# A change to a kernel

A Trainium2 kernel in Tile. Each change is traced through the code before it is run; then its result is given, and at the end why.

## The inputs

From the reference program:

~~~python
D_MODEL = 1024
BATCH = 1
SEQ = 1024
DEPTH = 1
GRID_W = 64
Q_BLOCK = 128
ROPE_THETA = 10000.0
EPS = 1e-6
MLA_HEADS = 8
MLA_NOPE_DIM = 64
MLA_ROPE_DIM = 32
MLA_V_DIM = 64
Q_LORA_RANK = 256
KV_LORA_RANK = 128
GQA_HEADS = 8
GQA_KV_HEADS = 2
GQA_HEAD_DIM = 64
IN_COLS = (Q_LORA_RANK, KV_LORA_RANK, MLA_ROPE_DIM,
           GQA_HEADS * GQA_HEAD_DIM, GQA_KV_HEADS * GQA_HEAD_DIM, GQA_KV_HEADS * GQA_HEAD_DIM)
D_IN = sum(IN_COLS)
MLA_OUT = MLA_HEADS * MLA_V_DIM
GQA_OUT = GQA_HEADS * GQA_HEAD_DIM
D_MIX = MLA_OUT + GQA_OUT
D_FF = 2816
N_MOD = 9
kernel_name = "hybrid_mla_gqa_macaron_adaln_encoder"
_drawn_inputs = setup_inputs
def setup_inputs(seed: int = 0) -> dict:
    key = jax.random.key(seed)
    ks = jax.random.split(key, 24)
    D, L = D_MODEL, DEPTH
    def w(k, shape, fan_in, mult=1.0):
        return jax.random.normal(k, shape, jnp.float32) * (fan_in ** -0.5) * mult
    def gain(k, shape):
        return 1.0 + 0.02 * jax.random.normal(k, shape, jnp.float32)
    return {
        "x": jax.random.normal(ks[0], (BATCH, SEQ, D), jnp.float32),
        "c": jax.random.normal(ks[1], (BATCH, D), jnp.float32),
        "w_ada": w(ks[2], (L, D, N_MOD * D), D, 0.5),
        "b_ada": 0.02 * jax.random.normal(ks[3], (L, N_MOD * D), jnp.float32),
        "g_ffn1": gain(ks[4], (L, D)),
        "w1_gu": w(ks[5], (L, D, 2 * D_FF), D),
        "w1_down": w(ks[6], (L, D_FF, D), D_FF),
        "g_mix": gain(ks[7], (L, D)),
        "w_in": w(ks[8], (L, D, D_IN), D),
        "g_q_lat": gain(ks[9], (L, Q_LORA_RANK)),
        "w_uq": w(ks[10], (L, Q_LORA_RANK, MLA_HEADS * (MLA_NOPE_DIM + MLA_ROPE_DIM)), Q_LORA_RANK),
        "g_kv_lat": gain(ks[11], (L, KV_LORA_RANK)),
        "w_ukv": w(ks[12], (L, KV_LORA_RANK, MLA_HEADS * (MLA_NOPE_DIM + MLA_V_DIM)), KV_LORA_RANK),
        "g_qhead": gain(ks[13], (L, GQA_HEAD_DIM)),
        "g_khead": gain(ks[14], (L, GQA_HEAD_DIM)),
        "g_out_mla": gain(ks[15], (L, MLA_OUT)),
        "g_out_gqa": gain(ks[16], (L, GQA_OUT)),
        "w_out": w(ks[17], (L, D_MIX, D), D_MIX),
        "g_ffn2": gain(ks[18], (L, D)),
        "w2_gu": w(ks[19], (L, D, 2 * D_FF), D),
        "w2_down": w(ks[20], (L, D_FF, D), D_FF),
        "g_final": gain(ks[21], (D,)),
    }
def setup_inputs(seed=0):
    import zlib
    import numpy as np
    out = dict(_drawn_inputs(seed))
    spreads = {}
    factors = {'g_ffn1': 8.0,
     'g_mix': 8.0,
     'g_q_lat': 8.0,
     'g_kv_lat': 8.0,
     'g_qhead': 8.0,
     'g_khead': 8.0,
     'g_out_mla': 64.0,
     'g_out_gqa': 64.0,
     'g_ffn2': 22.379,
     'g_final': 7.561}
    for name, (base, spread) in spreads.items():
        noise = np.random.default_rng([zlib.crc32(name.encode()), seed]).standard_normal(out[name].shape)
        drawn = base * np.exp(spread * noise) if base else spread * noise
        out[name] = __import__('jax').numpy.asarray(drawn.astype(out[name].dtype))
    for name, factor in factors.items():
        out[name] = (out[name] * factor).astype(out[name].dtype)
    return out
~~~

## The kernel

This version passes the check below. Parts that the changes do not touch are left out, as marked.

~~~python
from contextlib import ExitStack
import numpy as np
import concourse.bass as bass
import concourse.tile as tile
from concourse import mybir
from concourse.masks import make_identity
from concourse._compat import with_exitstack
F32 = mybir.dt.float32
BF16 = mybir.dt.bfloat16
F32R = mybir.dt.float32r
AF = mybir.ActivationFunctionType
ALU = mybir.AluOpType
# ... lines 13 to 15 left out
P = 128
D = 1024
S = 1024
KT = D // P
NT = S // P
FF = 2816
NF = FF // P
H = 8
EPS = 1e-6
RING = 9
# ... lines 26 to 32 stand in the diff
    return ap.bitcast(F32)
class Stream:
    def __init__(self, nc, rawp, ring):
        self.nc, self.ring = nc, ring
        self.raw_pools = {"raw": (lambda: rawp.tile([P, 2048], F32, tag="raw", name="raw"), RAWB)}
        self.raw_live = {}
        self.specs, self.where = [], {}
        self.n_dma = self.i = self.j = 0
        self.live = self.freed = 0
        self.hold = self.hold_step = 10 ** 6
        self.raws, self.units = {}, {}
    def add(self, src, steps, raw="raw"):
        for st in steps:
            if isinstance(st, tuple):
                self.where[st[0]] = len(self.specs)
        self.specs.append((src, steps, raw))
    def _dma_ahead(self):
        while self.n_dma < min(self.hold, len(self.specs)):
            srcs, _, kind = self.specs[self.n_dma]
# ... lines 52 to 54 left out
            alloc, bufs = self.raw_pools[kind]
            if self.raw_live.get(kind, 0) + need > bufs:
                return
            for src in srcs if many else [srcs]:
                if isinstance(src, tuple):
                    self.nc.sync.dma_start(src[0](), src[1])
                    continue
                raw = alloc()
                n = 1
                for d in src.shape[1:]:
                    n *= d
                dst = raw[:, 0:n]
                if len(src.shape) == 3:
                    dst = dst.rearrange("p (a b) -> p a b", a=src.shape[1])
                self.nc.sync.dma_start(dst, src)
                raws.append(raw[:, 0:n])
# ... lines 71 to 73 left out
    def split(self, key, ap):
        nc, n = self.nc, ap.shape[1]
        hi = self.ring.tile([P, 512], F32R, tag="uh", name="uh")
        lo = self.ring.tile([P, 512], F32R, tag="ul", name="ul")
        nc.scalar.copy(hi[:, 0:n], ap)
        nc.vector.tensor_tensor(lo[:, 0:n], ap, f32(hi[:, 0:n]), op=ALU.subtract)
        self.units[key] = (hi, lo)
        self.live += 1
    def _step(self):
        self._dma_ahead()
        src, steps, kind = self.specs[self.i]
        assert self.n_dma > self.i
        raw = self.raws[self.i]
        st = steps[self.j]
        if isinstance(st, tuple):
            key, sl, fn = st
            self.split(key, fn(raw) if fn else raw[:, sl])
        else:
            st(raw)
        self.j += 1
        if self.j == len(steps):
            self.raw_live[kind] -= len(raw) if isinstance(src, list) else 1
# ... lines 96 to 100 left out
    def pump(self, n=2):
        while n and self.i < min(self.hold_step, len(self.specs)):
            if self._next_is_block() and self.live >= RING:
                break
            self._step()
            n -= 1
        self.live -= self.freed
        self.freed = 0
# ... lines 109 to 117 left out
    def upto(self, i):
        while self.i < i:
            assert not (self._next_is_block() and self.live >= RING)
            self._step()
# ... lines 122 to 125 left out
class Background:
    def __init__(self):
        self.gens = []
    def spawn(self, gen):
        self.gens.append(gen)
        return gen
    def step(self):
        for g in list(self.gens):
            if next(g, self) is self:
                self.gens.remove(g)
    def finish(self, *which):
        while any(g in self.gens for g in which) if which else self.gens:
            self.step()
@with_exitstack
def encoder_layer(ctx: ExitStack, tc: tile.TileContext, a: dict, out: bass.AP):
    nc = tc.nc
    const = ctx.enter_context(tc.tile_pool(name="const", bufs=1))
    ring = ctx.enter_context(tc.tile_pool(name="ring", bufs=RING))
    rawp = ctx.enter_context(tc.tile_pool(name="rawp", bufs=RAWB))
    tmp = ctx.enter_context(tc.tile_pool(name="tmp", bufs=6))
    sm = ctx.enter_context(tc.tile_pool(name="sm", bufs=4))
    sp = ctx.enter_context(tc.tile_pool(name="sp", bufs=4))
    dram = ctx.enter_context(tc.tile_pool(name="dram", bufs=1, space=DRAM))
    st = Stream(nc, rawp, ring)
    st.raw_pools["graw"] = (lambda: t2("graw"), 2)
    bg = Background()
    def tick(n=2):
        bg.step()
        st.pump(n)
        ada_ticks[0] += 1
        if ada_ticks[0] % 2 == 0:
            ada.pump(1)
    t4pool = {}
    def t4(name, dt=F32):
        pool, bufs = t4pool["p"]
        return pool.tile([P, 1024], dt, tag="t4", name=name, bufs=bufs)
# ... lines 162 to 169 left out
    def inv_rms(ss, dims, r):
        v = small(ss.shape[1], "v")
        if isinstance(dims, int):
            nc.vector.tensor_scalar(v, ss, 1.0 / dims, EPS, op0=ALU.mult, op1=ALU.add)
        else:
            for i, d in enumerate(dims):
                nc.vector.tensor_scalar(v[:, i:i + 1], ss[:, i:i + 1], 1.0 / d, EPS, op0=ALU.mult, op1=ALU.add)
# ... lines 177 to 180 left out
    ones = const.tile([P, P], F32, name="ones")
    nc.vector.memset(ones, 1.0)
# ... lines 183 to 186 left out
    cact = const.tile([P, KT], F32, name="cact")
    xd = dram.tile([S, D], F32, name="xd")
    xd2 = dram.tile([S, D], F32, name="xd2")
    g_d = {nm: dram.tile([P, NF // 2, 512], F32, name=f"g_{nm}") for nm in ("A11", "A12", "A22", "S1", "S2", "S3", "S4")}
    ge_d = dram.tile([NE // 2, P, 512], F32, name="ge_d")
# ... lines 192 to 197 left out
    kg_d = dram.tile([2, P, S], F32, name="kg_d")
    v_d = dram.tile([H, P, NT, P], F32, name="v_d")
    vg_d = dram.tile([2, P, NT, P], F32, name="vg_d")
    modA = [const.tile([P, KT], F32, name=f"modA{i}") for i in range(3)]
    modB = [const.tile([P, KT], F32, name=f"modB{i}") for i in range(3)]
# ... lines 203 to 208 stand in the diff
    def use_banks(kinds):
        banks.update(kinds=kinds, n=0, pair=None)
    def ps2():
        return p2p.tile([P, 1024], F32, tag="ps2", name="ps2")
    def ps1():
        if banks["pair"] is not None:
            p = banks["pair"][:, 512:1024]
            banks["pair"] = None
            return p
        kind = banks["kinds"][banks["n"] % len(banks["kinds"])]
        banks["n"] += 1
        if kind[0] == "2":
            p = ps2()
            if kind == "2":
                banks["pair"] = p
            return p[:, 0:512]
        return (p0p if kind == "0" else p1p).tile([P, 512], F32, tag="ps1", name="ps1")
    use_banks(ALL_BANKS)
# ... lines 227 to 230 left out
    def ada_use(blk, kt):
        def use(raw):
            if kt == 0:
                if accs:
                    bg.finish()
                accs[blk] = t4("acc")
                nc.gpsimd.memset(accs[blk], 0.0)
                nc.sync.dma_start(accs[blk][0:1, :], a["b_ada"][blk:blk + 1, :])
            acc = accs[blk]
            nc.vector.scalar_tensor_tensor(out=acc, in0=raw, scalar=cact[:, kt:kt + 1], in1=acc,
                                           op0=ALU.mult, op1=ALU.add)
            if kt == KT - 1:
                bg.spawn(ada_done[blk]())
        return use
    for blk in (2, 4, 3, 5, 7, 6, 8):
        for kt in range(KT):
            ada.add(a["w_ada"][kt * P:(kt + 1) * P, blk * D:(blk + 1) * D], [ada_use(blk, kt)])
    def mod_cols(blk, i, gcol=None):
        yield
        acc = accs.pop(blk)
        p = ps1()
        for m in range(KT):
            nc.tensor.matmul(p[:, m:m + 1], acc[:, m * P:(m + 1) * P], ones[:, 0:1], start=True, stop=True)
        yield
        if gcol is None:
            nc.vector.tensor_copy(modB[i], p[:, 0:KT])
        else:
            nc.vector.scalar_tensor_tensor(out=modA[i], in0=p[:, 0:KT], scalar=1.0,
                                           in1=cols[:, gcol:gcol + KT], op0=ALU.add, op1=ALU.mult)
    def mod_gate(blk, scale, dst):
        yield
        acc = accs.pop(blk)
        for n in range(2):
            ns = slice(n * 512, (n + 1) * 512)
            p = ps1()
            nc.tensor.matmul(p, ones, acc[:, ns], start=True, stop=True)
# ... lines 267 to 275 left out
    def norm_gen(t, xt, i, hTh=None, hTl=None, hf=None):
        ss = small(1, "ss")
        sumsq(xt, ss)
        yield
        r = small(1, "r")
        inv_rms(ss, D, r)
        yield
        xn = t4("xn")
        nc.vector.tensor_scalar(xn, xt, r, None, op0=ALU.mult)
        yield
        c, q = divmod(t, 4)
        qs = slice(q * P, (q + 1) * P)
        p = [ps1().rearrange("p (k q) -> p k q", k=4) for half in range(2)]
        for k in range(KT):
            nc.tensor.transpose(out=p[k // 4][:, k % 4, :], in_=xn[:, k * P:(k + 1) * P], identity=ident)
        h = hf[c][:, :, qs] if hf else t4("h").rearrange("p (k q) -> p k q", k=KT)
        for k in range(KT):
            nc.scalar.activation(h[:, k, :], p[k // 4][:, k % 4, :], AF.Identity,
                                 scale=modA[i][:, k:k + 1], bias=modB[i][:, k:k + 1])
        if hf:
            return
        yield
# ... lines 298 to 300 left out
        nc.vector.tensor_tensor(dl, h, f32(dh), op=ALU.subtract)
    def alloc_hT(pool):
        hTh = [pool.tile([P, KT, 512], F32R, tag=f"hTh{c}", name=f"hTh{c}") for c in range(2)]
        hTl = [pool.tile([P, KT, 512], F32R, tag=f"hTl{c}", name=f"hTl{c}") for c in range(2)]
        return hTh, hTl
    def gated_add(x, p, gate):
        y = t2("gy")[:, 0:x.shape[1]]
        nc.vector.tensor_tensor(y, p, gate, op=ALU.mult)
        nc.vector.tensor_tensor(x, x, y, op=ALU.add)
    def bcast_row(pool, src, name):
        r = pool.tile([P, src.shape[0]], F32, name=name, bufs=1)
# ... lines 312 to 322 stand in the diff
                tmps[nm] = sp.tile([P, 512], F32, tag="S", name="S")
                get = lambda v: tmps[v] if isinstance(v, str) else raw[:, A[v]]
                eng.tensor_tensor(tmps[nm], get(x), get(y), op=op)
            return f
        def blk(nm, v):
            if isinstance(v, str):
                return ((i, u, nm), None, lambda raw: tmps[v])
            return ((i, u, nm), A[v], None)
        direct = not early
        steps = [comb("S1", nc.gpsimd, 2, 3, ALU.add), comb("S3", nc.gpsimd, 0, 2, ALU.subtract)]
        if direct:
            steps.append(blk("A11", 0))
        steps += [comb("S2", nc.vector, "S1", 0, ALU.subtract), blk("S2", "S2")]
        if direct:
            steps.append(blk("A12", 1))
        steps += [blk("S1", "S1"), blk("S3", "S3"), comb("S4", nc.vector, 1, "S2", ALU.subtract), blk("S4", "S4"),
                  blk("A22", 3)]
        return [(src, steps)]
    gtp = {}
    class GateUp:
        def __init__(self, i):
            self.i, self.Bh, self.Bl = i, {}, {}
            self.c1, self.s, self.bank, self.g = {}, {}, {}, {}
        def alloc(self, pool, names):
            for k2 in range(2):
                for nm in names:
                    h = pool.tile([P, 2, 512], F32R, name=f"{nm}h{k2}")
                    l = pool.tile([P, 2, 512], F32R, name=f"{nm}l{k2}")
                    for e in range(2):
                        self.Bh[nm, 2 * k2 + e] = h[:, e, :]
                        self.Bl[nm, 2 * k2 + e] = l[:, e, :]
# ... lines 354 to 370 stand in the diff
                ks = slice(kk * P, (kk + 1) * P)
                f, l = start and kk == 0, stop and kk == 3
                bh, bl = self.Bh[bn, kk], self.Bl[bn, kk]
                nc.tensor.matmul(p, wh[:, ks], bh, start=f, stop=False, skip_group_check=True)
                nc.tensor.matmul(p, wh[:, ks], bl, start=False, stop=False, skip_group_check=True)
                nc.tensor.matmul(p, wl[:, ks], bh, start=False, stop=l, skip_group_check=True)
            if kks[-1] == 3:
                st.release((self.i, u, wn))
        def keep_p1(self, u):
            self.c1[u] = t2("c1")
            nc.scalar.copy(self.c1[u], self.bank[u])
        def post(self, u, i, c, p, add=None):
            fp, ab = divmod(u, 2)
            if ab == 0:
                s = self.s[fp, i, c] = gtp["s"]()
                if add is not None:
                    nc.vector.tensor_tensor(s, p, add, op=ALU.add)
                nc.scalar.activation(s, p if add is None else s, AF.Silu)
            else:
                s = self.s.pop((fp, i, c))
                g = gtp["g"]()
                if add is not None:
                    nc.vector.tensor_tensor(g, p, add, op=ALU.add)
                nc.vector.tensor_tensor(g, p if add is None else g, s, op=ALU.mult)
                self.g[G_NAME[i, c]] = g
                self.g_out(fp, G_NAME[i, c])
        def g_out(self, fp, nm):
            g = self.g
            def put(nm):
                (nc.sync if nm[0] == "A" else nc.gpsimd).dma_start(g_d[nm][:, fp, :], g[nm])
# ... lines 401 to 404 left out
            if nm != "A21":
                put(nm)
            if nm == "A11":
                comb("S3", "A11", "A21", ALU.subtract)
            if nm == "A22":
                comb("S1", "A21", "A22", ALU.add, "A21")
                comb("S2", "S1", "A11", ALU.subtract, "A11")
                comb("S4", "A12", "S2", ALU.subtract, "A12")
        def early(self, prepare):
# ... lines 414 to 421 stand in the diff
                    for u in (u0, u0 + 1):
                        nm = ("A11", "B11") if qq < 2 else ("A12", "B21")
                        k0 = 2 * (qq % 2)
                        self.prod(self.bank[u], u, *nm, (k0, k0 + 1), qq < 2, True)
                        if qq == 1:
                            self.keep_p1(u)
                    bg.step()
                    st.pump(1)
            for u in range(NE):
                self.post(u, 0, 0, self.bank[u])
# ... lines 432 to 437 stand in the diff
            for u in range(NU):
                early = u < NE
                if early and u % 2:
                    self.g["A21"] = gtp["g"]()
                    nc.sync.dma_start(self.g["A21"], ge_d[u // 2])
                if not early:
                    self.bank[u] = ps1()
                    self.prod(self.bank[u], u, "A11", "B11", K4, True, True)
                    self.keep_p1(u)
                    tick()
                c1 = self.c1.pop(u)
                b = ps1()
                self.prod(b, u, "S2", "T2", K4, True, True)
                u2 = t2("U2")
                nc.vector.tensor_tensor(u2, b, c1, op=ALU.add)
                tick()
                if not early:
                    self.prod(self.bank[u], u, "A12", "B21", K4, False, True)
                    self.post(u, 0, 0, self.bank[u])
                    tick()
                self.prod(b, u, "S1", "T1", K4, False, True)
                u4 = t2("U4")
                nc.vector.tensor_tensor(u4, b, c1, op=ALU.add)
                tick()
                c = ps1()
                self.prod(c, u, "S3", "T3", K4, True, True)
                self.post(u, 1, 1, c, u4)
                tick()
                self.prod(b, u, "S4", "B22", K4, False, True)
                self.post(u, 0, 1, b, c1)
                tick()
                self.prod(c, u, "A22", "T4", K4, False, True)
                self.post(u, 1, 0, c, u2)
                del self.bank[u]
                tick()
    def gu_specs(i):
        for u in range(NU):
            for src, steps in unit_specs(i, u, "rest" if u < NE else None):
                st.add(src, steps)
    KP = NF // 2
    CH = ((0, 4), (4, 8), (8, KP))
    DOWN = (("A11", "B11"), ("A12", "B21"), ("S2", "T2"), ("S3", "T3"), ("S1", "T1"), ("A22", "T4"), ("S4", "B22"))
# ... lines 480 to 483 left out
    def down_specs(i):
        for j, (an, bn) in enumerate(DOWN):
            for n, (k0, k1) in enumerate(CH):
# ... lines 487 to 493 left out
                steps = []
                for k in range(k0, k1):
                    sl = slice((k - k0) * 512, (k - k0 + 1) * 512)
                    def add(o, x, y, eng, op=ALU.subtract, k=k):
                        def f(raw):
                            at = lambda q: wq_at(q, k, k + 1)
                            if o is None:
                                wq["t"] = sp.tile([P, 512], F32, tag="S", name="S")
                            eng.tensor_tensor(wq["t"] if o is None else at(o), at(x), at(y), op=op)
                        return f
# ... lines 504 to 507 left out
                    if bn == "T1":
                        steps.append(add(None, 3, 0, nc.vector))
                    steps.append(((i, an, k), None, lambda raw, sl=sl: raw[0][:, sl]))
                    if bn == "T1":
                        steps.append(((i, bn, k), None, lambda raw: wq["t"]))
                    else:
                        q = {"B11": 0, "T2": 0, "T3": 1, "B21": 2, "T4": 2, "B22": 3}[bn]
                        steps.append(((i, bn, k), None, lambda raw, q=q, k=k: wq_at(q, k, k + 1)))
                st.add(srcs, steps)
# ... lines 517 to 522 left out
    def down(i, x, gate, finish, before=None):
        acc = {}
        def mms(s, tt, j, k, start, stop):
# ... lines 526 to 528 left out
            tsl = slice(tt * P, (tt + 1) * P)
            p = acc[s][tt]
            nc.tensor.matmul(p, gh[:, tsl], wh, start=start, stop=False, skip_group_check=True)
            nc.tensor.matmul(p, gh[:, tsl], wl, start=False, stop=False, skip_group_check=True)
            nc.tensor.matmul(p, gl[:, tsl], wh, start=False, stop=stop, skip_group_check=True)
        def drain(p, c, half, last):
            for tt in range(4):
                if tt:
                    yield
                t = 4 * c + tt
                ns = slice(half * 512, (half + 1) * 512)
                gated_add(x[t][:, ns], p[tt], gate[:, ns])
                if last:
                    finish(t)
        for j, (c, half) in enumerate(((1, 0), (1, 0), (0, 0), (0, 1), (0, 1), (0, 0), (1, 1))):
            s = j % 2
            if j == 0:
                use_banks(ALL_BANKS)
                acc[0] = [ps1() for tt in range(4)]
                acc[1] = [ps1() for tt in range(4)]
            if j == 6:
                use_banks(PAIRS)
# ... lines 551 to 554 left out
            for k in range(nk):
                for tt in range(4):
                    mms(s, tt, j, k, start and k == 0, k == KP - 1)
                st.release((i, DOWN[j][0], k), (i, DOWN[j][1], k))
                tick(6)
            if j < 6:
                bg.spawn(drain(acc[s], c, half, j == 5))
        for tt in range(4):
            for k in range(nk, KP):
                mms(0, tt, 6, k, False, k == KP - 1)
            t = 4 + tt
            gated_add(x[t][:, 512:1024], acc[0][tt], gate[:, 512:1024])
            finish(t)
            if tt == 3:
                use_banks(ALL_BANKS)
                for k in range(nk, KP):
                    st.release((i, DOWN[6][0], k), (i, DOWN[6][1], k))
            tick(6)
# ... lines 573 to 586 stand in the diff
        for j in range(2):
# ... lines 588 to 596 stand in the diff
    down_specs(1)
    def units(nm, r, n):
        per = 512 // n
        tot = a[r].shape[1] // n
        st.add(a[r], [((nm, k // per), slice(k * n, min(k + per, tot) * n), None) for k in range(0, tot, per)])
    units("b", "w_in_b", 256)
    for j in range(2):
        st.add(a["w_in_c"][j], [(("c", 4 * j + k), slice(k * 512, (k + 1) * 512), None) for k in range(4)])
    for j in range(2):
        st.add(a["w_in_a"][j], [(("a", 4 * j + k), slice(k * 416, (k + 1) * 416), None) for k in range(4)])
    st.add(a["w_uq_p"], [(("up", 0), slice(0, 512), None)])
    st.add(a["w_uk_uq"], [((nm, k), slice(o, o + 512), None)
                          for nm, k, o in (("uk", 0, 0), ("un", 0, 1024), ("un", 1, 1536), ("uk", 1, 512))])
    hold_o = len(st.specs)
    for c in range(2):
# ... lines 612 to 620 stand in the diff
    down_specs(2)
    T_NAMES = ("B22", "T1", "T2", "T3", "T4")
    G_NAME = {(0, 0): "A21", (1, 0): "A22", (0, 1): "A11", (1, 1): "A12"}
    def gu_pools(es):
        gp = es.enter_context(tc.tile_pool(name="gp", bufs=1))
# ... lines 626 to 629 left out
    rs = ExitStack()
    R1 = rs.enter_context(tc.tile_pool(name="R1", bufs=1, side="right"))
    ffn = GateUp(1)
    ffn.alloc(R1, ("B11", "B21"))
    ss_ = ExitStack()
    hs_ = ExitStack()
# ... lines 636 to 642 stand in the diff
        for t in ts:
            nc.sync.dma_start(x[t], a["x"][t * P:(t + 1) * P, :])
    def start_gen(t):
        ss = small(1, "ss")
        sumsq(x[t], ss)
        yield
        r = small(1, "r")
        inv_rms(ss, D, r)
        yield
        xn = t4("xn")
        nc.vector.tensor_scalar(xn, x[t], r, None, op0=ALU.mult)
        yield
        c, q = divmod(t, 4)
        for half in range(2):
            p = ps1().rearrange("p (k q) -> p k q", k=4)
# ... lines 658 to 660 left out
            nc.scalar.copy(hf[c][:, half * 4:half * 4 + 4, q * P:(q + 1) * P], p)
    rows = t2("rows")[0:NROW, 0:P]
    nc.scalar.dma_start(rows, a["rows"])
    x_loads(range(4))
    pc = ps1()
    nc.tensor.transpose(out=pc[:, 0:NROW], in_=rows, identity=ident[0:NROW, 0:NROW])
# ... lines 667 to 705 stand in the diff
        nc.vector.tensor_copy(modB[0][:, ks], p[:, 0:2])
        nc.vector.scalar_tensor_tensor(out=modA[0][:, ks], in0=p[:, 2:4], scalar=1.0,
                                       in1=cols[:, C_GF1 + 2 * q:C_GF1 + 2 * q + 2], op0=ALU.add, op1=ALU.mult)
# ... lines 709 to 725 stand in the diff
    hs_.close()
    gs = ExitStack()
    gup = gu_pools(gs)
    ada.raw_pools["raw"] = (lambda: gup.tile([P, D], F32, tag="ada", name="ada", bufs=2), 2)
    ada.hold = ada.hold_step = 10 ** 6
    st.hold, st.hold_step = hold_d1 + 2, hold_d1
    ffn.run()
    while ada.i < len(ada.specs):
        ada.pump(1)
    bg.finish()
    gs.close()
    rs.close()
    ds_ = ExitStack()
    dp = ds_.enter_context(tc.tile_pool(name="dp", bufs=1))
    t4pool["p"] = (dp, 4)
    def hT_pools(es, side):
        return [es[c].enter_context(tc.tile_pool(name=f"hT{c}", bufs=2, side=side)) for c in range(2)]
    def hT_tile(hp, dt=F32R):
        return hp.tile([P, KT * 512], dt, tag="hT", name="hT")
    hs = [ExitStack(), ExitStack()]
    hps = hT_pools(hs, "right")
    qs_ = ExitStack()
    qp_ = qs_.enter_context(tc.tile_pool(name="wq", bufs=1, side="right"))
    wq_start(1, lambda c: hT_tile(hps[c], F32), qp_)
    x = [dp.tile([P, D], F32, name=f"x{t}") for t in range(NT)]
    st.hold = st.hold_step = hold_o
# ... lines 752 to 758 left out
    def hT_alloc():
        for l in (hTh, hTl):
            l.append(hT_tile(hps[len(l)]).rearrange("p (k q) -> p k q", k=KT))
    norms = {}
    def finish1(t):
# ... lines 764 to 766 left out
        norms[t] = bg.spawn(norm_gen(t, x[t], 1, hTh, hTl))
    down(1, x, gate, finish1, lambda j: x_load(range(4)) if j == 1 else None)
    qs_.close()
    zs1 = ExitStack()
    zp1 = zs1.enter_context(tc.tile_pool(name="zp1", bufs=1, side="right"))
    VG = zp1.tile([P, 2, NT, P], F32R, name="VG")
    kgraw = zp1.tile([P, NT, P], F32, name="kgraw")
    def in_proj(t, nm, n, last=None):
        c, q = divmod(t, 4)
        qs = slice(q * P, (q + 1) * P)
        p = ps1()
        per = 512 // n
        for k in range(KT):
            uh, ul = st.get((nm, k // per))
            ks = slice((k % per) * n, (k % per + 1) * n)
            mm3(p[:, 0:n], hTh[c][:, k, qs], hTl[c][:, k, qs], uh[:, ks], ul[:, ks], k == 0, k == KT - 1)
# ... lines 783 to 785 left out
    for t in range(NT):
        bg.finish(norms[t])
# ... lines 788 to 807 left out
    for nm, w in (("ct", 64), ("st", 64), ("cp", 32), ("sp", 32)):
# ... lines 809 to 844 left out
        for hf in range(2):
            nc.vector.tensor_tensor(wv[:, :, :, hf, :], sv[:, :, :, 1 - hf, :], tv[:, :, :, hf, :], op=ALU.mult)
        pr = t2("rpr")[:, 0:n * w].rearrange("p (h w) -> p h w", h=n)
        nc.vector.tensor_tensor(pr, src, ctab, op=ALU.mult)
# ... lines 849 to 876 left out
        hi = sp.tile([P, 512], F32R, tag="S", name="sph")
        lo = sp.tile([P, 512], F32R, tag="S", name="spl")
# ... lines 879 to 976 left out
            qp_st[0] = rawp.tile([P, 2048], F32R, tag="raw", name="qp").rearrange("p (s j c) -> p s j c", s=2, j=2)
# ... lines 978 to 984 left out
    def q_pe(t):
# ... lines 986 to 988 left out
        for k in range(2):
            ws = slice(k * 256, (k + 1) * 256)
# ... lines 991 to 997 left out
        vt = rawp.tile([P, 2048], F32R, tag="raw", name="vt")[:, 0:1024].rearrange("p (h e) -> p h e", h=H)
# ... lines 999 to 1045 left out
    def at_pool(name, bufs=1):
        return ats.enter_context(tc.tile_pool(name=name, bufs=bufs, side="right"))
# ... lines 1048 to 1098 left out
        po = p1p.tile([P, 512], F32, tag="ps1", name="po")
# ... lines 1100 to 1105 left out
    def o_out(g):
        gr = groups.pop(g)
        hd = heads[g // 4]
        pr = p1p.tile([P, 512], F32, tag="ps1", name="pr")
# ... lines 1110 to 1116 left out
        nc.vector.tensor_tensor(oall[g % 4 // 2][:, hd.cb, t0:t0 + 2, hd.hcol:hd.hcol + 64], osum,
                                rl.unsqueeze(2).broadcast_to([P, 2, 64]), op=ALU.mult)
    ap_ = at_pool("ap", 2)
    php.append(at_pool("ph0"))
    zs.close()
    kvp.append(at_pool("kv1"))
    php.append(at_pool("ph1"))
    use_banks(SINGLES)
# ... lines 1125 to 1128 left out
    for s in range(NQ + LAG + 3):
# ... lines 1130 to 1135 left out
        if 0 <= b < NQ:
# ... lines 1137 to 1145 left out
            es = slice(e * P, (e + 1) * P)
            pts = []
            for n in range(2):
                pt = ps1().rearrange("p (k q) -> p k q", k=4)
# ... lines 1150 to 1158 left out
        if 0 <= b < NQ:
            for n in range(2):
                nsl = slice(4 * n, 4 * n + 4)
                nc.vector.tensor_tensor(gr.pl[:, nsl, es], pts[n], f32(gr.ph[:, nsl, es]), op=ALU.subtract)
# ... lines 1163 to 1168 left out
        if s % 2 == 0 or s < FS:
            fill_step()
        if s % 2 or s < FS:
            bg.step()
        st.pump(1)
    assert not groups and not fill
    ats.close()
    ls_.close()
    use_banks(SIX)
    ws = ExitStack()
# ... lines 1179 to 1185 stand in the diff
    gout = t4w.tile([P, D], F32, name="gout", bufs=1)
    nc.sync.dma_start(gout, a["g_out"].partition_broadcast(P))
    gout = gout.rearrange("p (j w) -> p j w", j=8)
    def xw_load(t):
        x[t] = xwp.tile([P, D], F32, tag="xw", name="xw")
        nc.sync.dma_start(x[t], xd[t * P:(t + 1) * P, :])
    def o_gen(t):
        c, tt = divmod(t, 4)
        ss = small(2, "sso")
        junk = t2("junko")
        for n in range(2):
            nc.scalar.activation(junk.rearrange("p (j w) -> p j w", j=4), oall[c][:, 4 * n:4 * n + 4, tt, :], AF.Square,
                                 accum_out=ss[:, n:n + 1])
        yield
        r = small(2, "ro")
        inv_rms(ss, 512, r)
        yield
        on = t4("on").rearrange("p (j w) -> p j w", j=8)
        for n in range(2):
            nsl = slice(4 * n, 4 * n + 4)
# ... lines 1206 to 1213 stand in the diff
                nc.tensor.transpose(out=p[:, k, :], in_=on[:, 4 * n + k, :], identity=ident)
            nsl = slice(4 * n, 4 * n + 4)
# ... lines 1216 to 1225 stand in the diff
    for c in range(2):
        for n in range(4):
            nsl = slice(n * 256, (n + 1) * 256)
            for tt in range(4):
                t = 4 * c + tt
                bg.finish(ogens[t])
                p = ps1()
                for k in range(KT):
                    js = slice((k % 2) * 256, (k % 2 + 1) * 256)
                    uh, ul = st.get(("o", c, n, k // 2))
# ... lines 1236 to 1243 stand in the diff
                    if c == 1 and tt == 0:
                        hf[1] = hT_tile(hps[0], F32).rearrange("p (k q) -> p k q", k=KT)
                    nc.sync.dma_start(xd2[t * P:(t + 1) * P, :], x[t])
                    norms[t] = bg.spawn(norm_gen(t, x[t], 2, hf=hf))
                if tt == 3:
                    st.release(*[("o", c, n, j) for j in range(4)])
# ... lines 1250 to 1275 stand in the diff
    st.hold, st.hold_step = hold_d2 + 2, hold_d2
    ffn.run()
    gs.close()
    rs.close()
    fs = ExitStack()
    hps2 = hT_pools([fs, fs], "left")
    wq_start(2, lambda c: hT_tile(hps2[c], F32), fs.enter_context(tc.tile_pool(name="wq3", bufs=1)))
    dp = fs.enter_context(tc.tile_pool(name="dp2", bufs=1))
    t4pool["p"] = (dp, 3)
    x = [dp.tile([P, D], F32, name=f"z{t}") for t in range(NT)]
    st.hold = st.hold_step = 10 ** 6
# ... lines 1287 to 1297 left out
    def final_gen(t):
        ss = small(1, "ss")
        sumsq(x[t], ss)
        yield
        r = small(1, "r")
        inv_rms(ss, D, r)
        yield
        y = t4("yo")
        nc.vector.scalar_tensor_tensor(out=y, in0=x[t], scalar=r, in1=gfin, op0=ALU.mult, op1=ALU.mult)
        nc.sync.dma_start(out[t * P:(t + 1) * P, :], y)
    down(2, x, gate, lambda t: bg.spawn(final_gen(t)), before2)
    bg.finish()
    fs.close()
def _layout(inp):
# ... lines 1312 to 1316 left out
    o["b_ada01"] = b.transpose(1, 0, 2).reshape(4, 512)
    w = g["w_ada"][0].reshape(2, 4, P, 9, D)[:, :, :, 0:2].reshape(2, 4, P, 2, 4, 256)
    o["w_ada01"] = w.transpose(4, 0, 2, 1, 3, 5).reshape(4, 2, P, 2048)
    for k in ("g_qhead", "g_khead", "g_final"):
        o[k] = g[k].reshape(-1)
    for i in "12":
        w = g[f"w{i}_gu"][0].reshape(2, 4, P, 2, NF // 2, 2, P)
        o[f"w{i}_gu"] = w.transpose(4, 3, 2, 5, 0, 1, 6).reshape(NF // 2, 2, P, 2048)
# ... lines 1325 to 1338 left out
    w = g["w_out"][0].reshape(KT, P, 4, 256)
    o["w_out_r"] = w.transpose(2, 1, 0, 3).reshape(4, P, 2048)
    for cn, sn, dim in (("ct", "st", 64), ("cp", "sp", 32)):
# ... lines 1342 to 1348 left out
        for pos in (row, col):
            ang = (pos[:, None] * inv[None, :]).astype(np.float32)
            cc, s_ = np.cos(ang), np.sin(ang)
            cs += [cc, cc]
            sn_ += [-s_, s_]
        for nm, tb in ((cn, cs), (sn, sn_)):
# ... lines 1355 to 1370 left out
~~~

## The check

Each version is built for the chip and then run in the instruction-level simulator with its race detector on. The run must end, and the outputs must be finite and agree with the reference within bounds. A version can fail by a data race, a semaphore race, a deadlock, NaN or inf, wrong values, a read of memory that it has not written, or a refusal by the build. The simulator fills memory that was never written with NaN and refuses most reads of bytes that still belong to an earlier tile. Tile gives a tile its slot at its first write; tiles of one tag take their slots in the order in which the code first writes them, while other ready work may be reordered; a deadlock over slots is found when the kernel is built.

## Change 1, to the kernel above

~~~diff
--- before.py
+++ after.py
@@ -26,7 +26,9 @@
 RAWB = 2
 NE = 4
 TAIL = 3
-FS = 4
+QB = 1
+BN = 1
+FS = 2
 MLA_SCALE = 96.0 ** -0.5
 GQA_SCALE = 0.125
 def f32(ap):
@@ -203,6 +205,7 @@
     p0p = ctx.enter_context(tc.tile_pool(name="p0", bufs=3, space=PSUM))
     p2p = ctx.enter_context(tc.tile_pool(name="p2", bufs=2, space=PSUM))
     p1p = ctx.enter_context(tc.tile_pool(name="p1", bufs=1, space=PSUM))
+    BUT_ONE = ("0", "0", "0", "2", "2")
     SIX = ("0", "0", "0", "1", "2 low", "2 low")
     ALL_BANKS, PAIRS, SINGLES = ("0", "0", "0", "1", "2", "2"), ("2", "2"), ("0",)
     banks = {}
@@ -312,11 +315,13 @@
         nc.sync.dma_start(r, src.partition_broadcast(P))
         return r
     NU = NF
+    def first_spec(i, fp):
+        src = a[f"w{i}_gu"][fp, :, :, 0:1024].rearrange("e p c -> p e c")
+        return src, [((i, 2 * fp + e, nm), slice(e * 1024 + o, e * 1024 + o + 512), None)
+                     for nm, o in (("A11", 0), ("A12", 512)) for e in range(2)]
     def unit_specs(i, u, early):
         src = a[f"w{i}_gu"][u // 2, u % 2]
         A = [slice(j * 512, (j + 1) * 512) for j in range(4)]
-        if early == "first":
-            return [(src[:, 0:1024], [((i, u, "A11"), A[0], None), ((i, u, "A12"), A[1], None)])]
         tmps = {}
         def comb(nm, eng, x, y, op):
             def f(raw):
@@ -354,17 +359,19 @@
         def split_b(self, nm, kk, src, eng):
             nc.scalar.copy(self.Bh[nm, kk], src)
             eng.tensor_tensor(self.Bl[nm, kk], src, f32(self.Bh[nm, kk]), op=ALU.subtract)
-        def build(self, hf, kk):
+        def build(self, hf, kk, part):
             b11, b21, b12, b22 = hf[0][:, kk, :], hf[0][:, kk + 4, :], hf[1][:, kk, :], hf[1][:, kk + 4, :]
-            nc.gpsimd.tensor_tensor(b11, b12, b11, op=ALU.subtract)
-            self.split_b("B22", kk, b22, nc.vector)
-            nc.gpsimd.tensor_tensor(b12, b22, b12, op=ALU.subtract)
-            nc.vector.tensor_tensor(b22, b22, b11, op=ALU.subtract)
-            self.split_b("T2", kk, b22, nc.vector)
-            self.split_b("T1", kk, b11, nc.vector)
-            nc.vector.tensor_tensor(b21, b21, b22, op=ALU.subtract)
-            self.split_b("T3", kk, b12, nc.vector)
-            self.split_b("T4", kk, b21, nc.gpsimd)
+            if part == 0:
+                nc.gpsimd.tensor_tensor(b11, b12, b11, op=ALU.subtract)
+                self.split_b("T1", kk, b11, nc.vector)
+                nc.vector.tensor_tensor(b11, b22, b11, op=ALU.subtract)
+                self.split_b("T2", kk, b11, nc.vector)
+            else:
+                nc.gpsimd.tensor_tensor(b12, b22, b12, op=ALU.subtract)
+                self.split_b("T3", kk, b12, nc.vector)
+                self.split_b("B22", kk, b22, nc.vector)
+                nc.vector.tensor_tensor(b21, b21, b11, op=ALU.subtract)
+                self.split_b("T4", kk, b21, nc.gpsimd)
         def prod(self, p, u, wn, bn, kks, start, stop):
             wh, wl = st.get((self.i, u, wn))
             for kk in kks:
@@ -414,8 +421,7 @@
             for u in range(NE):
                 self.bank[u] = ps1()
             for q in range(5):
-                if q < 4:
-                    prepare(q)
+                prepare(q)
                 for u0, qq in ((0, q), (2, q - 1)):
                     if not 0 <= qq < 4:
                         continue
@@ -432,6 +438,30 @@
                 self.bank[u] = None
                 if u % 2:
                     nc.sync.dma_start(ge_d[u // 2], self.g["A21"])
+        def early2(self, prepare):
+            K4 = (0, 1, 2, 3)
+            for u in range(NE):
+                self.bank[u] = ps1()
+                self.prod(self.bank[u], u, "A11", "B11", K4, True, True)
+                self.keep_p1(u)
+                st.pump(2)
+                if u == QB:
+                    builds = prepare()
+                if u >= QB:
+                    for k in range(BN):
+                        next(builds, None)
+                bg.step()
+            for u in range(NE):
+                self.prod(self.bank[u], u, "A12", "B21", K4, False, True)
+                self.post(u, 0, 0, self.bank[u])
+                self.bank[u] = None
+                if u % 2:
+                    nc.sync.dma_start(ge_d[u // 2], self.g["A21"])
+                st.pump(2)
+                for k in range(BN):
+                    next(builds, None)
+            for _ in builds:
+                pass
         def run(self):
             use_banks(SIX)
             K4 = (0, 1, 2, 3)
@@ -573,14 +603,9 @@
     acc01 = {}
     def use01(q, kt):
         def use(raw):
-            e = kt % 4
-            src = raw[:, e * 512:(e + 1) * 512]
-            cc = cact[:, kt:kt + 1]
-            if e == 3:
-                nc.gpsimd.tensor_scalar(acc01[q][2 + kt // 4], src, cc, None, op0=ALU.mult)
-                return
-            ac = acc01[q][e % 2]
-            nc.vector.scalar_tensor_tensor(out=ac, in0=src, scalar=cc, in1=ac, op0=ALU.mult, op1=ALU.add)
+            ac = acc01[q]
+            nc.vector.scalar_tensor_tensor(out=ac, in0=raw[:, kt % 4 * 512:(kt % 4 + 1) * 512], scalar=cact[:, kt:kt + 1],
+                                           in1=ac, op0=ALU.mult, op1=ALU.add)
         return use
     ends01 = []
     for q in range(4):
@@ -588,9 +613,7 @@
             st.add(a["w_ada01"][q, j], [use01(q, 4 * j + e) for e in range(4)], raw="raw01")
         ends01.append(len(st.specs))
         if q < 2:
-            for u in (2 * q, 2 * q + 1):
-                for src, steps in unit_specs(1, u, "first"):
-                    st.add(src, steps)
+            st.add(*first_spec(1, q))
     hold_u0 = len(st.specs) + 1
     gu_specs(1)
     hold_d1 = len(st.specs)
@@ -612,9 +635,8 @@
         for n in range(4):
             st.add(a["w_out_r"][n], [(("o", c, n, j), slice(j * 512, (j + 1) * 512), None) for j in range(4)])
     hold_f2 = len(st.specs)
-    for u in range(NE):
-        for src, steps in unit_specs(2, u, "first"):
-            st.add(src, steps)
+    for fp in range(NE // 2):
+        st.add(*first_spec(2, fp))
     hold_g2 = len(st.specs)
     gu_specs(2)
     hold_d2 = len(st.specs)
@@ -636,7 +658,7 @@
     hfp = hs_.enter_context(tc.tile_pool(name="hfp", bufs=2))
     hf = [hfp.tile([P, KT, 512], F32, tag="oh", name="hf") for c in range(2)]
     xs = ss_.enter_context(tc.tile_pool(name="xs", bufs=1, side="right"))
-    st.raw_pools["raw01"] = (lambda: xs.tile([P, 2048], F32, tag="raw01", name="raw01", bufs=3), 3)
+    st.raw_pools["raw01"] = (lambda: xs.tile([P, 2048], F32, tag="raw01", name="raw01", bufs=4), 4)
     t4pool["p"] = (xs, 2)
     x = [xs.tile([P, D], F32, name=f"x{t}") for t in range(NT)]
     def x_loads(ts):
@@ -667,39 +689,37 @@
     nc.vector.tensor_copy(cols, pc[:, 0:NROW])
     nc.scalar.activation(cact, cols[:, 0:KT], AF.Silu)
     def acc_new(q):
-        acc01[q] = [xs.tile([P, 512], F32, tag=f"acc{j}", name=f"acc{j}", bufs=2) for j in range(2)]
-        for ac in acc01[q]:
-            nc.gpsimd.memset(ac, 0.0)
-        acc01[q] += [xs.tile([P, 512], F32, tag="pp", name="pp", bufs=4) for j in range(2)]
-        nc.scalar.dma_start(acc01[q][0][0:1, :], a["b_ada01"][q:q + 1, :])
+        ac = xs.tile([P, 512], F32, tag="acc", name="acc", bufs=2)
+        nc.gpsimd.memset(ac, 0.0)
+        nc.scalar.dma_start(ac[0:1, :], a["b_ada01"][q:q + 1, :])
+        acc01[q] = ac
+    use_banks(BUT_ONE)
+    modp = p1p.tile([P, 512], F32, tag="ps1", name="modp")
     acc_new(0)
     acc_new(1)
     st.hold, st.hold_step = ends01[-1] + 2, ends01[-1]
     st._dma_ahead()
+    x_loads(range(4, 8))
     for t in range(4):
         bg.spawn(start_gen(t))
         bg.step()
     bg.finish()
     def modulate(c, k):
-        if c == 1:
-            nc.vector.tensor_scalar(hf[c][:, k, :], hf[c][:, k, :], modA[0][:, k:k + 1], modB[0][:, k:k + 1],
-                                    op0=ALU.mult, op1=ALU.add)
-            return
         nc.scalar.activation(hf[c][:, k, :], hf[c][:, k, :], AF.Identity,
                              scale=modA[0][:, k:k + 1], bias=modB[0][:, k:k + 1])
     def prepare1(q):
-        if q == 2:
+        if q == 4:
+            for kk in range(4):
+                ffn.build(hf, kk, 1)
+            return
+        if q == 1:
             for t in range(4, 8):
                 bg.spawn(start_gen(t))
                 bg.step()
-        st.upto(ends01[q] + (2 if q < 2 else 0))
-        if q == 1:
-            x_loads(range(4, 8))
-        p = ps1()
+        st.upto(ends01[q] + (1 if q < 2 else 0))
+        p = modp[:, 4 * q:4 * q + 4]
         for m in range(4):
-            for j, ac in enumerate(acc01[q]):
-                nc.tensor.matmul(p[:, m:m + 1], ac[:, m * P:(m + 1) * P], ones[:, 0:1], start=j == 0,
-                                 stop=j == len(acc01[q]) - 1)
+            nc.tensor.matmul(p[:, m:m + 1], acc01[q][:, m * P:(m + 1) * P], ones[:, 0:1], start=True, stop=True)
         if q < 2:
             acc_new(q + 2)
         ks = slice(2 * q, 2 * q + 2)
@@ -709,17 +729,16 @@
         for k in (2 * q, 2 * q + 1):
             modulate(0, k)
             ffn.split_b("B11" if k < 4 else "B21", k % 4, hf[0][:, k, :], nc.vector)
-        if q == 2:
+        if q == 3:
             bg.finish()
             ss_.close()
             R2.append(rs.enter_context(tc.tile_pool(name="R2", bufs=1, side="right")))
             ffn.alloc(R2[0], T_NAMES)
             st.hold, st.hold_step = hold_u0 + 1, hold_u0
-        if q >= 2:
-            for kk in (2 * q - 4, 2 * q - 3):
+            for kk in range(4):
                 modulate(1, kk)
                 modulate(1, kk + 4)
-                ffn.build(hf, kk)
+                ffn.build(hf, kk, 0)
     R2 = []
     gtp["s"], gtp["g"] = lambda: t2("es"), lambda: t2("eg")
     ffn.early(prepare1)
@@ -1179,7 +1198,9 @@
     wt = ExitStack()
     t4w = wt.enter_context(tc.tile_pool(name="t4w", bufs=3, side="right"))
     t4pool["p"] = (t4w, 3)
-    oTp = ws.enter_context(tc.tile_pool(name="oTp", bufs=6, side="right"))
+    oA = ExitStack()
+    oTpA = oA.enter_context(tc.tile_pool(name="oTpA", bufs=3))
+    oTp = ws.enter_context(tc.tile_pool(name="oTp", bufs=5, side="right"))
     xwp = ws.enter_context(tc.tile_pool(name="xwp", bufs=6, side="right"))
     oT, x, hf = {}, {}, {}
     gate = bcast_row(t4w, gd[1], "gate")
@@ -1206,8 +1227,9 @@
             nc.vector.scalar_tensor_tensor(out=on[:, nsl], in0=oall[c][:, nsl, tt, :], scalar=r[:, n:n + 1],
                                            in1=gout[:, nsl], op0=ALU.mult, op1=ALU.mult)
         yield
-        oh = oTp.tile([P, KT, P], F32R, tag="oth", name="oth")
-        ol = oTp.tile([P, KT, P], F32R, tag="otl", name="otl")
+        pool = oTpA if t < 3 else oTp
+        oh = pool.tile([P, KT, P], F32R, tag="oth", name="oth")
+        ol = pool.tile([P, KT, P], F32R, tag="otl", name="otl")
         for n in range(2):
             p = ps1().rearrange("p (k q) -> p k q", k=4)
             for k in range(4):
@@ -1216,10 +1238,15 @@
             nc.scalar.copy(oh[:, nsl, :], p)
             nc.vector.tensor_tensor(ol[:, nsl, :], p, f32(oh[:, nsl, :]), op=ALU.subtract)
         oT[t] = (oh, ol)
+    rs = ExitStack()
+    def b_gen():
+        for k in range(KT):
+            ffn.split_b("B11" if k < 4 else "B21", k % 4, hf[0][:, k, :], nc.vector)
+            yield
     ogens = {}
     for t in range(6):
         xw_load(t)
-    for t in range(6):
+    for t in range(5):
         ogens[t] = bg.spawn(o_gen(t))
         bg.step()
     norms = {}
@@ -1236,8 +1263,8 @@
                     mm3(p[:, 0:256], oT[t][0][:, k, :], oT[t][1][:, k, :], uh[:, js], ul[:, js], k == 0, k == KT - 1)
                 gated_add(x[t][:, nsl], p[:, 0:256], gate[:, nsl])
                 if n == 3:
-                    if c == 0 and tt < 2:
-                        ogens[6 + tt] = bg.spawn(o_gen(6 + tt))
+                    if c == 0 and tt < 3:
+                        ogens[5 + tt] = bg.spawn(o_gen(5 + tt))
                     if c == 0 and tt == 0:
                         bg.finish(*[ogens[j] for j in range(4)])
                         hf[0] = hT_tile(hps[0], F32).rearrange("p (k q) -> p k q", k=KT)
@@ -1250,26 +1277,29 @@
                 if c == 1 and n == 0 and tt < 2:
                     bg.finish(norms[tt])
                     xw_load(6 + tt)
+                if c == 1 and n == 0 and tt == 3:
+                    bg.finish(*[norms[t] for t in range(4)])
+                    oA.close()
+                    ffn = GateUp(2)
+                    ffn.alloc(rs.enter_context(tc.tile_pool(name="R1b", bufs=1)), ("B11", "B21"))
+                    bg.spawn(b_gen())
                 if c == 1 and n == 3:
                     st.hold, st.hold_step = hold_g2 + 1, hold_g2
                 tick()
-    bg.finish(*[norms[t] for t in range(4)])
-    rs = ExitStack()
-    ffn = GateUp(2)
-    ws.close()
-    R1 = rs.enter_context(tc.tile_pool(name="R1b", bufs=1))
-    ffn.alloc(R1, ("B11", "B21"))
-    def prepare2(q):
-        for k in (2 * q, 2 * q + 1):
-            ffn.split_b("B11" if k < 4 else "B21", k % 4, hf[0][:, k, :], nc.vector)
+    def prepare2():
+        bg.finish()
+        ws.close()
+        wt.close()
+        ffn.alloc(rs.enter_context(tc.tile_pool(name="R2b", bufs=1)), T_NAMES)
+        def builds():
+            for part in range(2):
+                for kk in range(4):
+                    ffn.build(hf, kk, part)
+                    yield
+        return builds()
     gtp["s"], gtp["g"] = lambda: t2("es"), lambda: t2("eg")
-    ffn.early(prepare2)
-    bg.finish()
-    wt.close()
-    R2 = rs.enter_context(tc.tile_pool(name="R2b", bufs=1))
-    ffn.alloc(R2, T_NAMES)
-    for kk in range(4):
-        ffn.build(hf, kk)
+    use_banks(ALL_BANKS)
+    ffn.early2(prepare2)
     hs[0].close()
     gs = ExitStack()
     gu_pools(gs)
~~~

### Trace

1. The diff in order:
 - `FS` goes from 4 to 2, changing the early trips of the attention loop. `QB = 1` and `BN = 1` are new.
 - `BUT_ONE` is a bank list without pool p1.
 - `first_spec` loads A11 and A12 of two units in one DMA.
 - `build` splits into parts 0 and 1.
 - `early` calls `prepare(4)`; `early2` is new.
 - `use01` has one accumulator per q. `raw01` has 4 buffers.
 - `modp` is one PSUM bank for all q. x loads and start_gens come earlier.
 - Output phase: `oTpA` (3, left), `oTp` 6 to 5, `R1b` allocated inside the loop, `b_gen`. `prepare2` closes pools and returns the builds.

2. `first_spec`. `w1_gu` is (11, 2, 128, 2048); `[fp, :, :, 0:1024]` rearranged gives [128, 2, 1024], n = 2048. The destination takes `a=2`, so unit e sits at e*1024. Slices e*1024+0 and e*1024+512 are A11 and A12, the old columns 0:512 and 512:1024. All 2048 columns are written.

3. Stream indices. q=0 has specs 0,1, then first spec 2; q=1 has 3,4 and 5; q=2 has 6,7; q=3 has 8,9. `ends01` = 2, 5, 8, 10, and `upto(ends01[q] + 1)` reaches 3 and 6. Each first spec makes 4 blocks, so live is 4 then 8; the assert tests against 9 and sees at most 7 before the last block. Prefetch takes 0,1,3,4 (four raw01) and 2,5 (two raw), then stops at 6 until a slot is returned. Pumps at q=1 step spec 6, which uses `acc01[2]`, made by `acc_new(2)` at q=0. Pumps at q=2 use `acc01[3]`, made at q=1.

4. Accumulators. Tag acc has 2 slots; the third is written after the q=0 matmuls in code, the last readers of the first. Memset, bias row and accumulation touch one tile, so Tile orders them. One matmul per column with `start=True, stop=True` replaces four accumulated ones, and all eight kt land in `ac`. The sum is the same.

5. `modp`. Do 16 columns in one bank with `start=True` destroy each other? Per the Trainium skill on PSUM, a first matmul clears bits in the zero region, not data, and no column is accumulated later. The columns 4q..4q+3 stay readable. VectorE reads against later PE writes are in one tile, which Tile serializes by bank.

6. Banks in `early`. BUT_ONE gives a cycle of 7: 0,0,0,2l,2h,2l,2h. Start_gens 0 to 3 take 8 calls; the four held banks are then 0,0,2l,2h. Start_gens 4 to 7 take 2l,2h,0,0,0,2l,2h,2l. One p0 slot and one pair are free throughout, and `modp` has p1 alone. No transpose waits on a held bank. `run` later uses p1 after modp's last read at q=3.

7. `build`. Part 0: b11 = b12-b11 = T1, split; b11 = b22-T1 = T2, split. Part 1: b12 = b22-b12 = T3; B22 split from untouched b22; b21 = b21-b11 = B21-T2 = T4. The old formulas agree. At q=3 all of modA[0], modB[0] and hf[0] are complete, then hf[1] is modulated for all 8 k; part 1 runs at q=4 before `hs_.close()`. B11 and B21 were split earlier. GpSimd operands are all SBUF.

8. `ss_.close()` at q=3 follows `upto(10)`, the matmuls and `bg.finish()`, so every access to xs is already written. xs is 32 (raw01) + 4 (acc) + 8 (t4) + 32 (x) = 76 KiB against 80 before.

9. `FS`. Trip s=3 loses one `fill_step`. The fill list and its length are in left-out lines; whether `assert not groups and not fill` or a head's data depends on that step cannot be settled here.

10. Output phase tiles. t=0,1,2 go to oTpA (3 slots), t=3..7 to oTp (5 slots): nothing rotates. oTpA's last readers are at c=0, n=3; `oA.close()` comes at c=1, n=0, tt=3. On the left oTpA is the last opened pool, and `R1b` opens after its close. Initial ogens are 0..4, with 5,6,7 spawned at c=0, n=3, tt=0..2; each has a `bg.finish(ogens[t])` before `oT[t]`. For t4w, o5/n0 allocate at one tick and consume at the next before o6/n1 allocate: at most 2 of 3 live.

11. Space after R1b opens, in KiB: ring 36, rawp 16, sp 8, t2 tiles about 12 (tag unseen), hps[0] 32, t4w 12+4+4, oTp 40, xwp 24, R1b 32: 220 = 225,280 bytes, plus about 2.5 KiB for const and sm. The same accounting of the passing early phase gives 72 + hfp 32 + R1 32 + xs 80 = 216. The Trainium skill gives 224 KiB active and about 208 after DMA scratch; the passing 216 shows that either the scratch is not charged in full here or a common term is smaller. Against 229,376 bytes, 220 plus 2.5 KiB (227,840) fits narrowly. Before R1b opens: 188 + 24 = 212. The exact total cannot be formed, because t2, const and the allocator limit are unseen. No overflow is shown, but this stays open as the main risk.

12. `b_gen` reads hf[0] after `bg.finish` of norms 0..3, and `ffn` is already GateUp(2) with B11/B21 allocated. It needs 9 steps; 13 ticks remain before `early2`. hf[1] takes its slot at n=3, when all ogens are finished.

13. `early2` banks, ALL_BANKS: bank0 = 0; norm5 takes 0,0; bank1 = p1; `prepare2` finishes norm6 (2l,2h) and norm7 (2l,2h); bank2 = 0, bank3 = 0. The p0 slots of norm5 are released by its activations. Each bank tile is private, so `start=False` for A12 adds onto A11 with its bits intact. tmp: four c1 plus es and eg are 6 of 6; es and eg of units 0/1 are released without needing a later tile.

14. `early2` ring. At n=3: 4 o blocks, then 2, 2 and 1 first blocks reach 9, and pump breaks. Release leaves 5; pumps at u=0 and u=1 load the remaining 3. No get meets a full ring. Eight builds: three at u=1..3, four in the second loop, one in the tail, all before `hs[0].close()`. Closing ws, then wt, follows right-side stack order, and R2b's 80 KiB gives 216 in total.

15. Weighing: algebra, indices, slot counts and bank rotations close. The riskiest new access is R1b written beside live oTp and xwp; `oA.close()` and the cut to `bufs=5` make the room. Left open are a build refusal for space and the unseen fill list. The forecast is that it passes.

Verdict before the run: it passes the check (chance of passing: 75 in 100).

### Result

The version passed the check.

## Why change 1 passed

A near version deadlocked:

~~~text
DeadlockException: Deadlock detected!
Tile ps1_475 (needed by I-476, InstMatmult from kernel.py::689) is waiting for a slot of tag 'ps1' (without tag= or offset=, a tile's tag is its name) of pool 'p1' (bufs=1); all of that tag's slots are held by ps1_263.
Tile ps2_481 (needed by I-482, InstMatmult from kernel.py::689) is waiting for a slot of tag 'ps2' (without tag= or offset=, a tile's tag is its name) of pool 'p2' (bufs=2); all of that tag's slots are held by ps2_264, ps2_265.
Tile xn_504 (needed by I-505, InstTensorScalarPtr from kernel.py::682) is waiting for a slot of tag 't4' of pool 'xs' (bufs=2); all of that tag's slots are held by xn_445, xn_487.
[cut]
~~~

From that version to this one (the hunks that bear on the fault; 5 others are left out):

~~~diff
--- before.py
+++ after.py
@@ -208,4 +206,5 @@
     p2p = ctx.enter_context(tc.tile_pool(name="p2", bufs=2, space=PSUM))
     p1p = ctx.enter_context(tc.tile_pool(name="p1", bufs=1, space=PSUM))
+    BUT_ONE = ("0", "0", "0", "2", "2")
     SIX = ("0", "0", "0", "1", "2 low", "2 low")
     ALL_BANKS, PAIRS, SINGLES = ("0", "0", "0", "1", "2", "2"), ("2", "2"), ("0",)
@@ -700,5 +693,7 @@
         nc.gpsimd.memset(ac, 0.0)
         nc.scalar.dma_start(ac[0:1, :], a["b_ada01"][q:q + 1, :])
-        acc01[q] = ac, ps1()
+        acc01[q] = ac
+    use_banks(BUT_ONE)
+    modp = p1p.tile([P, 512], F32, tag="ps1", name="modp")
     acc_new(0)
     acc_new(1)
@@ -722,13 +713,12 @@
                 ffn.build(hf, kk, 1)
             return
-        if q == 2:
+        if q == 1:
             for t in range(4, 8):
                 bg.spawn(start_gen(t))
                 bg.step()
         st.upto(ends01[q] + (1 if q < 2 else 0))
-        ac, p = acc01[q]
+        p = modp[:, 4 * q:4 * q + 4]
         for m in range(4):
-            nc.tensor.matmul(p[:, m:m + 1], ac[:, m * P:(m + 1) * P], ones[:, 0:1], start=False, stop=True,
-                             skip_group_check=True)
+            nc.tensor.matmul(p[:, m:m + 1], acc01[q][:, m * P:(m + 1) * P], ones[:, 0:1], start=True, stop=True)
         if q < 2:
             acc_new(q + 2)
~~~

The tightest place is PSUM while `early` holds four unit banks, drained only after its q loop, as `start_gen` for tiles 4 to 7 still needs banks.

The near version used `ALL_BANKS` and took a `ps1()` in each `acc_new`. By count: `pc` takes "0"; two accumulators take "0", "0"; four start generators take 1,2,2,2,2,0,0,0; the unit banks then take p1, both halves of one pair and half of the second. That fits the message's holders `ps1_263`, `ps2_264`, `ps2_265`. Accumulators 2 and 3 take the second pair's other half and one "0". Tile 4 gets "0","0"; tile 5 then asks p1 and a pair, most likely `ps1_475` and `ps2_481`. The `xn_504` wait probably follows from the stalled generators.

Here `use_banks(BUT_ONE)` resets the list and `modp` alone owns p1. The first generators use 0,0,0,2,2,2,2,0; units hold 0,0 and one pair. One p0 slot and one pair stay free, and tiles 4 to 7 use 2,2,0,0,0,2,2,2. `modp` serves all q, so no accumulator holds a rotating bank.

The deciding rule, from the message: a tile waits until a slot of its tag and pool is released. Code order fixes who holds the slots.

On a chip. No chip run of this version is shown, and a pass in the simulator leaves that open.

The trace in hindsight. Step 6 decided it: its bank sequence recounts exactly, including two p0 slots and one pair held. Step 5 supplied the companion fact that separate columns of `modp` are safe with `start=True`. 

Recounted: xs 76 KiB against 80, the 220 KiB sum, 13 ticks for 9 steps, and eight builds as 3+4+1.

The pass settles the open space doubt of step 11 for the build, and the fill list of step 9 for this check. Step 9 rested on left-out lines; steps 11 and 13 also leaned on unseen small tiles and on t2's tag, and step 10 on the left-side pool order.

To carry over. When a change adds a PSUM tile or moves work that draws from a rotating bank list while other banks are held to the end of a loop, run the rotation call by call, and check that each pool still asked for has a slot that is freed without waiting for that loop's end, or that nothing the loop's end needs waits behind the tile that asks.
